# A change to a kernel

A Trainium2 kernel in raw Bass. Each change is traced through the code before it is run; then its result is given, and at the end why.

## The inputs

From the reference program:

~~~python
D_MODEL = 1024
BATCH = 1
SEQ = 1024
DEPTH = 2
N_A = DEPTH // 2
N_B = DEPTH - N_A
N_HEADS = 16
HEAD_DIM = D_MODEL // N_HEADS
CONV_WIDTH = 3
D_FF = ((8 * D_MODEL // 3 + 255) // 256) * 256
DILATED_GROUPS = ((128, 1), (512, 4), (2048, 16))
BLOCK = 128
EPS = 1e-6
kernel_name = "yoco_shortconv_dilated_alibi_trunk"
_drawn_inputs = setup_inputs
def setup_inputs(seed: int = 0) -> dict:
    key = jax.random.key(seed)
    ks = jax.random.split(key, 12)
    f32 = jnp.float32
    nrm = lambda k, shape, fan_in: jax.random.normal(k, shape, f32) * (fan_in ** -0.5)
    return {
        "x": jax.random.normal(ks[0], (BATCH, SEQ, D_MODEL), f32),
        "norm_g": 1.0 + 0.05 * jax.random.normal(ks[1], (DEPTH, 4, D_MODEL), f32),
        "conv_in_w": nrm(ks[2], (N_A, D_MODEL, 3 * D_MODEL), D_MODEL),
        "conv_w": nrm(ks[3], (N_A, CONV_WIDTH, D_MODEL), CONV_WIDTH),
        "conv_out_w": nrm(ks[4], (N_A, D_MODEL, D_MODEL), D_MODEL),
        "kv_norm_g": 1.0 + 0.05 * jax.random.normal(ks[5], (D_MODEL,), f32),
        "kv_w": nrm(ks[6], (D_MODEL, 2 * D_MODEL), D_MODEL),
        "q_w": nrm(ks[7], (N_B, D_MODEL, D_MODEL), D_MODEL),
        "o_w": nrm(ks[8], (N_B, D_MODEL, D_MODEL), D_MODEL),
        "ffn_in_w": nrm(ks[9], (DEPTH, D_MODEL, 2 * D_FF), D_MODEL),
        "ffn_out_w": nrm(ks[10], (DEPTH, D_FF, D_MODEL), D_FF),
    }
def setup_inputs(seed=0):
    import zlib
    import numpy as np
    out = dict(_drawn_inputs(seed))
    spreads = {}
    factors = {}
    for name, (base, spread) in spreads.items():
        noise = np.random.default_rng([zlib.crc32(name.encode()), seed]).standard_normal(out[name].shape)
        drawn = base * np.exp(spread * noise) if base else spread * noise
        out[name] = __import__('jax').numpy.asarray(drawn.astype(out[name].dtype))
    for name, factor in factors.items():
        out[name] = (out[name] * factor).astype(out[name].dtype)
    return out
~~~

## The kernel

This version passes the check below. Parts that the changes do not touch are left out, as marked.

~~~python
from contextlib import ExitStack
import numpy as np
import concourse.bass as bass
from concourse import mybir
F32 = mybir.dt.float32
F32R = mybir.dt.float32r
BF16 = mybir.dt.bfloat16
F16 = mybir.dt.float16
I32 = mybir.dt.int32
ALU = mybir.AluOpType
ACT = mybir.ActivationFunctionType
P = 128
HALF = 512
# ... lines 14 to 17 left out
SPLIT_RING = 3
CREDIT = 16
UP_AHEAD = 5
# ... lines 21 to 23 left out
PRODUCTS = 7
RIGHT_OF = (T3_X, B22_X, B11_X, B21_X, T1_X, T2_X, T4_X)
SUM_OF = {0: 0, 1: 3, 4: 1, 5: 2}
RAW_OF = {2: (0, 0), 3: (0, 1), 6: (1, 1)}
# ... lines 28 to 33 stand in the diff
SECOND_AT = (194, 212, 214, 160, 162, 164, 166)
# ... lines 35 to 47 left out
        self.count = len(rounds)
        self.at = {pm: q for q, pm in enumerate(rounds)}
# ... lines 50 to 83 left out
    def product(self, q):
        return self.order[q]
# ... lines 86 to 95 left out
        self.sem = sem
        self.start = {}
        total = CREDIT
        for ph in PHASES:
            self.start[ph] = total
            total += per_phase.get(ph, 0)
    def at(self, phase, count):
        return self.sem, count + self.start[phase]
def trunk(nc, x, norm_g, conv_in_w, conv_w, conv_out_w, kv_norm_g, kv_w, q_w, o_w,
          ffn_in_w, ffn_out_w, out):
    _, SEQ, D = x.shape
    TT = SEQ // P
    KT = D // P
    DFF = ffn_out_w.shape[1]
    FT = DFF // P
    HT = TT // 2
    HD = 64
    PAIRS = D // P
    STEPS = 2 * TT
    CHUNK = KT * P
    LEADS = 2 * 3 + HT
# ... lines 117 to 123 stand in the diff
        chunk0[ph] = total
        total += chunks.get(ph, 0)
    CHUNKS = total
    with ExitStack() as ctx:
        sem = lambda name: ctx.enter_context(nc.semaphore(name))
# ... lines 129 to 147 left out
        def at(kb, name, shape, dt=F32):
            return nc.alloc_sbuf_tensor_at(name, [P, *shape], dt, offset=base + int(kb * KB))
# ... lines 150 to 152 left out
        x_hi = at(48, "x_hi", [KT, SEQ], F32R)
        x_lo = at(80, "x_lo", [KT, SEQ], F32R)
        y_hi = at(0, "y_hi", [KT, SEQ], F32R)
        y_lo_end = at(32, "y_lo_end", [KT // 2, SEQ], F32R)
        mix_attn = at(16, "mix_attn", [2, KT, HALF])
        mix_of = {"norm1": [mix_conv[:, i, :, 1, :] for i in range(2)],
                  "norm3": [mix_attn[:, 1 - i] for i in range(2)]}
# ... lines 160 to 165 stand in the diff
        down_second = [at(kb, f"down_second{i}", [HALF]) for i, kb in enumerate(SECOND_AT)]
        raw_up = [at((144, 160)[i], f"raw_up{i}", [2, CHUNK]) for i in range(2)]
        xn = at(152, "xn", [2, D])
        y_lo_start = at(152, "y_lo_start", [KT // 2, SEQ], F32R)
# ... lines 170 to 174 left out
        up_split = at(168, "up_split", [PRODUCTS, 2, HALF], F32R)
        junk = at(192, "junk", [D], BF16)
        t4_tile = at(194, "t4_tile", [KT // 2, P])
        xr = at(196, "xr", [KT // 2, HALF])
# ... lines 179 to 185 stand in the diff
        second_up = at(198, "second_up", [HALF])
        third_gate = at(200, "third_gate", [HALF])
        gate2 = at(202, "gate2", [HALF])
# ... lines 189 to 214 left out
        def y_lo_rows(k):
            return (y_lo_start if k < KT // 2 else y_lo_end)[:, k % (KT // 2)]
# ... lines 217 to 224 left out
        psum = ctx.enter_context(nc.psum_tensor("banks", [P, 8, HALF], F32))
        bank = lambda b: psum[:, b, :]
        two_banks = lambda b: psum[:, b:b + 2, :].rearrange("p a c -> p (a c)")
        hid_spill = nc.dram_tensor("hid_spill", (7, FT // 2, P, HALF), F32, kind="Internal").ap()
# ... lines 229 to 234 stand in the diff
        mix_out = [sem(f"mix_out{i}") for i in range(2)]
        x_in = [sem(f"x_in{t}") for t in range(TT)]
# ... lines 237 to 242 left out
        def signal(name, **per_phase):
            return Signal(sem(name), per_phase)
        every_norm = {f"norm{i}": TT for i in range(5)}
        with_post = {f"norm{i}": TT for i in range(1, 5)}
# ... lines 247 to 261 stand in the diff
        s_done = signal("s_done", attn=STEPS * PAIRS)
        p_turned = signal("p_turned", attn=STEPS * PAIRS)
# ... lines 264 to 271 stand in the diff
        m5_taken = signal("m5_taken", **of_down(HT))
        m1_taken = signal("m1_taken", **of_down(HT))
        xn_first = signal("xn_first", norm2=HT)
        sq0_done = signal("sq0_done", conv_out=TT, oproj=TT, **of_down(HT))
# ... lines 276 to 285 stand in the diff
        lead_hi = signal("lead_hi", attn=LEADS)
# ... lines 287 to 294 left out
        lo_ready = signal("lo_ready", **chunks)
        u_done = signal("u_done", conv_in=2 * KT)
        mix_first = signal("mix_first", conv_out=TT, oproj=TT)
        mix_done = signal("mix_done", conv_out=TT, oproj=TT, down0=TT, down1=TT)
# ... lines 299 to 308 stand in the diff
        c21_done = signal("c21_done", **of_sets)
# ... lines 310 to 317 stand in the diff
        m4_added = signal("m4_added", **of_down(HT))
# ... lines 319 to 335 left out
# ... lines 336 to 341 stand in the diff
        left_gained = signal("left_gained", **of_down(HT))
        mean0_done = signal("mean0_done", conv_out=TT, oproj=TT, **of_down(HT))
        mean1_done = signal("mean1_done", **with_post)
        x_new = signal("x_new", **with_left)
# ... lines 346 to 352 stand in the diff
        def grant(eng, *signals):
            for s in signals:
                eng.sem_inc(s.sem, CREDIT)
        tile_of = lambda a, t: a[:, :, t * P:(t + 1) * P]
        by_tile = lambda a: a.rearrange("p (k c) -> p k c", c=P)
# ... lines 358 to 408 left out
        def token_bank(ph, half, t):
            i = t % HT
            if ph == "oproj" and not half and t < HT:
                return PROJ + t % 2
            return side_of(half) + (HT - 1 - i if half and t >= HT else i)
# ... lines 414 to 421 left out
        def up_part(ph, p, part):
            return up_split[:, UP_SLOTS[ph][p], part, :]
        def down_part(ph, q):
# ... lines 425 to 430 stand in the diff
            pool_last = [LOWED_POOL[ph].index((t, i)) + 1 for t in tiles if (t, i) in LOWED_POOL[ph]]
            dve_last = [LOWED_DVE[ph].index((t, i)) + 1 for t in tiles if (t, i) in LOWED_DVE[ph]]
            if pool_last:
                eng.wait_ge(*tc_lo_done.at(ph, max(pool_last)))
# ... lines 435 to 442 left out
        OF_MIXER = ("norm1", "norm3")
# ... lines 444 to 474 left out
        RUN = 3
# ... lines 476 to 480 left out
        ORDER = ((0, 0), (1, 0), (0, 1), (1, 1), (2, 0), (2, 1))
# ... lines 482 to 485 left out
        SCORE, PROB, OUT, TURN, PROJ = 0, 2, 4, 5, 6
        OPENING = ((0, 0), (1, 0), (0, 1), (2, 0), (1, 1), (2, 1))
# ... lines 488 to 497 left out
        def _(sp):
            def column_chunk(w, col):
                return w.rearrange("(k p) n -> p k n", p=P)[:, :, bass.ds(col, P)]
# ... lines 501 to 610 left out
            with nc.allow_non_contiguous_dma("per-feature gains and taps"):
                def load_x(t):
                    sp.dma_start(resid[:, t, :], x[0, t * P:(t + 1) * P, :]).then_inc(x_in[t], 16)
# ... lines 614 to 619 stand in the diff
                    load_x(t)
# ... lines 621 to 627 left out
                sp.dma_start(gains[:, 2, :], norm_g[1, 0].rearrange("(k p) -> p k", p=P)) \
# ... lines 629 to 641 stand in the diff
# ... lines 642 to 718 left out
        def _(pe):
# ... lines 720 to 803 left out
            def turn_lead(j):
# ... lines 805 to 808 left out
                for t in range(many):
                    for k in range(2):
                        mm = pe.transpose(lead_banks(j)[:, t, k, :],
                                          by_tile(resid[:, t0 + t, :])[:, 2 * q + k, :], ident[:])
                mm.then_inc(lead_turned.sem, 1)
            token_rows = {"conv_out": (lambda k: y_hi[:, k], y_lo_rows),
                          "oproj": (lambda k: x_hi[:, k], lambda k: x_lo[:, k])}
# ... lines 816 to 821 stand in the diff
                    pe.wait_ge(*xl_ready.at(norm_ph, HT - 1 if t < HT + 2 else HT))
# ... lines 823 to 862 left out
            def conv_in_product(g, pos):
                f = pos // 3
                weights(pos + 1, "conv_in", g * 6)
                def free(h):
                    if pos % 3 == 0:
                        pe.wait_ge(*u_done.at("conv_in", g * 4 + (2 * f - 1 + h)))
                    elif pos % 3 == 1:
                        pe.wait_ge(*ymul_done.at("conv_in", g * 4 + (2 * f - 1 + h)))
# ... lines 871 to 883 stand in the diff
# ... lines 884 to 956 left out
            def down_layer(ph, norm_ph, turning):
                up = ph.replace("down", "up")
                NP = plan.pairs
# ... lines 960 to 1092 left out
                        tile_chunk("oproj", "norm3", c, t)
# ... lines 1094 to 1180 left out
        @program.scalar
# ... lines 1182 to 1188 stand in the diff
                if n >= CHUNKS:
                    return
                s = n % RAW_RING
                if chunk0["attn"] <= n < chunk0["oproj"] + 2:
                    act.wait_ge(w_scaled.sem, moving + (n - chunk0["attn"] + 1
                                                        + w_scaled.start["attn"]))
                elif isinstance(moving, int):
# ... lines 1196 to 1202 stand in the diff
                elif n == chunk0["oproj"] + HT - 1:
                    for e in range(2):
                        act.wait_ge(k_stacked[e], 32 * PAIRS)
                elif n == chunk0["oproj"] + KT - 1:
                    act.wait_ge(*pv_done.at("attn", STEPS * PAIRS))
                if n > chunk0["oproj"] + KT + 1:
                    act.wait_ge(chunk_done.sem, n - SPLIT_RING + 1 + CREDIT)
                elif n < chunk0["oproj"] + HT:
                    act.wait_ge(chunk_done.sem, moving + (min(n - SPLIT_RING + 1, chunk0["oproj"]) + CREDIT))
                else:
                    act.wait_ge(chunk_done.sem, n - HT + 1 + CREDIT)
                act.copy(w_split(n)[:, 0, :], raw(n)).then_inc(hi_ready.sem, 1)
            def product(ph, h, a_count, n_count):
                if h == 0:
                    act.wait_ge(*half_done.at(ph, a_count))
                else:
                    act.wait_ge(*chunk_done.at(ph, n_count))
# ... lines 1220 to 1286 left out
            def norm0():
                _, _, _, lag_split = LAG["norm0"]
                for i in range(TT + lag_split):
                    if i in (TT // 2, TT // 2 + 2):
                        prepare((i - TT // 2) // 2)
                    if i < TT:
                        second_square("norm0", i)
                    if i >= lag_split:
                        high_part("norm0", i - lag_split)
# ... lines 1296 to 1418 left out
# ... lines 1419 to 1424 stand in the diff
                    if c == HT - 1:
# ... lines 1426 to 1447 stand in the diff
                up = ph.replace("down", "up")
                if q < DOWN_RING:
                    act.wait_ge(*up_done.at(up, PRODUCTS * (FT - 1) + 2 * (q + 1)))
# ... lines 1451 to 1682 left out
        def _(dve):
            grant(dve, lo_ready, u_done, tap_done, ymul_done, yl_done, mix_first, mix_done, x_new_right,
                  up_lo, u2_done, u3_done, c22_done, c21_done, c12_done, c11_done,
                  v_sum_done, hid1_done, hid2_done, mix_made,
# ... lines 1687 to 1693 stand in the diff
                    return
                dve.wait_ge(hi_ready.sem, moving + (n + 1 + CREDIT))
                dve.tensor_tensor(w_split(n)[:, 1, :], raw(n), f32(w_split(n)[:, 0, :]), ALU.subtract) \
                   .then_inc(lo_ready.sem, 1)
            def product(ph, h, a_count, n_count):
                if h == 0:
                    dve.wait_ge(*half_done.at(ph, a_count))
                else:
                    dve.wait_ge(*chunk_done.at(ph, n_count))
# ... lines 1703 to 1767 left out
            def right_added(ph, t):
# ... lines 1769 to 1771 left out
                dve.scalar_tensor_tensor(out=x_tile, in0=right(mixed(ph, t)),
                                         scalar=rstd1[:, t:t + 1], in1=x_tile,
                                         op0=ALU.mult, op1=ALU.add).then_inc(x_new_right.sem, 1)
            def whole_added(ph, t):
                dve.wait_ge(*mix_done.at(AFTER[ph], t + 1))
# ... lines 1777 to 1784 stand in the diff
            def normed(ph, t):
                dve.wait_ge(*rstd2_done.at(ph, t + 1))
                if ph in pres:
                    if ph == "norm0":
                        dve.wait_ge(*xt_turned.at(ph, t - 1))
                    ins = dve.scalar_tensor_tensor(out=xn_tile(ph, t), in0=by_tile(resid[:, t, :]),
                                                   scalar=rstd2[:, t:t + 1], in1=by_tile(g_pre[:]),
                                                   op0=ALU.mult, op1=ALU.mult)
                else:
                    ins = dve.tensor_scalar(xn_tile(ph, t), by_tile(resid[:, t, :]),
# ... lines 1795 to 1806 left out
            def norm0():
                _, _, lag_xn, lag_split = LAG["norm0"]
                dve.wait_ge(pre_in, 16 * pres["norm0"])
                for i in range(TT + lag_split):
                    if i == TT // 2 + 2:
                        prepare(0)
                        prepare(1)
                    if i >= lag_split:
                        low_part("norm0", i - lag_split)
                    if 0 <= i - lag_xn < TT:
                        normed("norm0", i - lag_xn)
# ... lines 1818 to 1946 left out
# ... lines 1947 to 1952 stand in the diff
# ... lines 1953 to 1955 left out
            dve.wait_ge(*xt_turned.at("norm0", TT))
# ... lines 1957 to 2005 stand in the diff
# ... lines 2006 to 2383 left out
# ... lines 2384 to 2390 stand in the diff
                step[0] += 1
                pool.wait_ge(*setup_step.at("norm0", step[0]))
# ... lines 2393 to 2409 left out
            def norm0():
                for t in range(TT):
                    inverse_root(square2, mean2, rstd2, t, sq2_done, mean2_done, rstd2_done, "norm0")
# ... lines 2413 to 2534 left out
            def weight_sums(ph, n, which=(0, 1, 2, 3)):
# ... lines 2536 to 2541 left out
                for i, (out_, a, b, op) in enumerate((
# ... lines 2543 to 2546 left out
                    if n:
                        pool.wait_ge(*up_lo.at(ph, PRODUCTS * (n - 1) + (1, 5, 6, 2)[i]))
                    if i >= 2:
                        pool.wait_ge(*summed.at(ph, 4 * n + i))
                    pool.tensor_tensor(weight_sum(out_), a, b, op).then_inc(summed.sem, 1)
# ... lines 2552 to 2558 stand in the diff
# ... lines 2559 to 2613 left out
~~~

## The check

Each version is built for the chip and then run in the instruction-level simulator with its race detector on. The run must end, and the outputs must be finite and agree with the reference within bounds. A version can fail by a data race, a semaphore race, a deadlock, NaN or inf, wrong values, a read of memory that it has not written, or a refusal by the build. The simulator fills memory that was never written with NaN and refuses most reads of bytes that still belong to an earlier tile. The race detector takes semaphore waits and drains, with what follows from them, as order. Queue order serves between TensorE's matmuls and transposes, except in the row-tile case below; on another engine it does not order a compute instruction's write after an earlier compute instruction's read, whatever the distance. It also counts as data races, when nothing orders them, two engines on one PSUM bank and 32-partition quadrant, reads included; two matmuls from different row tiles of one tiling mode into one bank and quadrant; and two Pool instructions in which different Q7 cores both read or both write the same 16 partitions, the cores being counted from each operand's start partition. A wait on an engine's compute instruction covers its earlier compute instructions. Most reads of SBUF or PSUM bytes last written under another tensor's name are refused, padding included.

## Change 1, to the kernel above

~~~diff
--- before.py
+++ after.py
@@ -28,6 +28,11 @@
 UP_BANKS = (3, 2, 6, 7, 0, 1, 4, 5)
 UP_SLOTS = {"up0": (2, 3, 4, 5, 0, 1, 6), "up1": (4, 5, 2, 3, 0, 1, 6)}
 DOWN_SLOTS = {"down0": (1, 2, 0), "down1": (2, 1, 0)}
+CT3, CB22, CB11, CB21, CT2, CT1, CT4 = range(7)
+CONV_SUM = {CT3: 0, CB22: 3, CT2: 2, CT1: 1}
+CONV_RAW = {CB11: (0, 0), CB21: (0, 1), CT4: (1, 1)}
+CONV_BANKS = (4, 5, 6, 7, 0, 1, 2, 3)
+CONV_PLAIN = 6
 M3, M5, M1, M4, M7, M2, M6 = range(7)
 DOWN_RING = 3
 DOWN_AT = (144, 148, 152, 156, 8, 12, 16, 20, 40, 44)
@@ -117,7 +122,8 @@
     assert SEQ == D == 1024 and FT % 2 == 0 and FT >= 4
     plan = DownPlan(FT // 2)
     QN = plan.count
-    chunks = {"conv_in": 3 * KT, "conv_out": 2 * KT, "attn": 3 * PAIRS, "oproj": 2 * KT}
+    CSETS = 3 * (KT // 2 - 1)
+    chunks = {"conv_in": CONV_PLAIN, "conv_out": 2 * KT, "attn": 3 * PAIRS, "oproj": 2 * KT}
     chunk0 = {}
     total = 0
     for ph in PHASES:
@@ -160,6 +166,11 @@
         acc_tile = [at(24 + 4 * t if t < HT else 196 + 4 * (t - HT), f"acc_tile{t}", [D])
                     for t in range(TT)]
         resid = at(112, "resid", [TT, D])
+        y_raw = at(112, "y_raw", [KT, SEQ])
+        t_raw = at(120, "t_raw", [3, KT // 2, HALF])
+        t_split = at(0, "t_split", [3, 2, KT // 2, HALF], F32R)
+        t1_low_sum = at(8, "t1_low_sum", [KT // 2, HALF])
+        t3_low_sum = at(40, "t3_low_sum", [KT // 2, HALF])
         raw_first = at(144, "raw_first", [RAW_RING, CHUNK])
         raw_second = at(160, "raw_second", [RAW_RING, CHUNK])
         down_raw = [at(kb, f"down_raw{i}", [2, HALF]) for i, kb in enumerate(DOWN_AT)]
@@ -179,7 +190,6 @@
         t3 = at(204, "t3", [KT // 2, HALF])
         g_pre = at(212, "g_pre", [D])
         c_gate = at(196, "c_gate", [2, HALF])
-        y = at(200, "y", [2, HALF])
         u = at(204, "u", [SEQ + 2])
         taps = at(209, "taps", [3, KT])
         first_up = at(196, "first_up", [HALF])
@@ -229,6 +239,7 @@
         x_spill = nc.dram_tensor("x_spill", (TT, P, D), F32, kind="Internal").ap()
         raw_in = [sem(f"raw_in{i}") for i in range(RAW_RING)]
         up_in = [sem(f"up_in{i}") for i in range(2)]
+        set_in = [sem(f"set_in{i}") for i in range(2)]
         hid_out = [sem(f"hid_out{i}") for i in range(2)]
         down_in = [sem(f"down_in{i}") for i in range(len(DOWN_AT))]
         second_in = [sem(f"second_in{i}") for i in range(len(SECOND_AT))]
@@ -247,15 +258,17 @@
         with_left = {"norm2": HT, "norm4": HT}
         with_pre = {f"norm{i}": TT for i in range(4)}
         turned = {**with_pre, "oturn": HT}
-        of_sets = {"up0": FT, "up1": FT}
+        of_sets = {"conv_in": CSETS, "up0": FT, "up1": FT}
+        of_products = {ph: PRODUCTS * n for ph, n in of_sets.items()}
+        of_ffn = {"up0": FT, "up1": FT}
         of_down = lambda n: {"down0": n, "down1": n}
         of_blocks = {"norm1": HT, "norm3": HT}
-        half_done = signal("half_done", conv_in=3 * KT, attn=3 * PAIRS)
+        half_done = signal("half_done", conv_in=CONV_PLAIN, attn=3 * PAIRS)
         chunk_done = signal("chunk_done", **chunks)
         tok_done = signal("tok_done", conv_out=4 * (HT - 1), oproj=4 * (HT - 1))
         down_done = signal("down_done", **of_down(QN))
         down_tile = signal("down_tile", **of_down((HT - 1) * 7))
-        up_done = signal("up_done", up0=PRODUCTS * FT, up1=PRODUCTS * FT)
+        up_done = signal("up_done", **of_products)
         xt_turned = signal("xt_turned", **turned)
         lead_turned = signal("lead_turned", attn=LEADS)
         v_turned = signal("v_turned", attn=2 * PAIRS)
@@ -264,8 +277,9 @@
         pv_done = signal("pv_done", attn=STEPS * PAIRS)
         o_turned = signal("o_turned", attn=STEPS * PAIRS)
         hi_ready = signal("hi_ready", **chunks)
-        c_done = signal("c_done", conv_in=2 * KT)
+        c_done = signal("c_done", conv_in=4)
         yh_done = signal("yh_done", conv_in=2 * KT)
+        t_hi_done = signal("t_hi_done", conv_in=4)
         mix_scaled = signal("mix_scaled", **with_left)
         down_hi = signal("down_hi", **of_down(2 * QN))
         m3_taken = signal("m3_taken", **of_down(HT))
@@ -276,10 +290,10 @@
         sq1_done = signal("sq1_done", **with_post)
         sq2_done = signal("sq2_done", **with_pre)
         xh_ready = signal("xh_ready", **turned)
-        up_hi = signal("up_hi", up0=PRODUCTS * FT, up1=PRODUCTS * FT)
+        up_hi = signal("up_hi", **of_products)
         s1_done = signal("s1_done", **of_sets)
-        silu1_done = signal("silu1_done", **of_sets)
-        silu2_done = signal("silu2_done", **of_sets)
+        silu1_done = signal("silu1_done", **of_ffn)
+        silu2_done = signal("silu2_done", **of_ffn)
         xr_done = signal("xr_done", **of_blocks)
         t3_hi_done = signal("t3_hi_done", **of_blocks)
         tc_hi_done = signal("tc_hi_done", norm1=3 * HT, norm3=3 * HT)
@@ -299,10 +313,13 @@
         tap_done = signal("tap_done", conv_in=6 * KT)
         ymul_done = signal("ymul_done", conv_in=2 * KT)
         yl_done = signal("yl_done", conv_in=2 * KT)
+        t_sum_done = signal("t_sum_done", conv_in=7)
+        t_lo_done = signal("t_lo_done", conv_in=4)
+        conv_used = signal("conv_used", conv_in=CSETS)
         x_new_right = signal("x_new_right", **with_post)
         xn_ready = signal("xn_ready", norm0=TT, norm1=TT, norm2=HT, norm3=TT)
         xl_ready = signal("xl_ready", **turned)
-        up_lo = signal("up_lo", up0=PRODUCTS * FT, up1=PRODUCTS * FT)
+        up_lo = signal("up_lo", **of_products)
         u2_done = signal("u2_done", **of_sets)
         u3_done = signal("u3_done", **of_sets)
         c22_done = signal("c22_done", **of_sets)
@@ -310,8 +327,8 @@
         c12_done = signal("c12_done", **of_sets)
         c11_done = signal("c11_done", **of_sets)
         v_sum_done = signal("v_sum_done", **of_sets)
-        hid1_done = signal("hid1_done", **of_sets)
-        hid2_done = signal("hid2_done", **of_sets)
+        hid1_done = signal("hid1_done", **of_ffn)
+        hid2_done = signal("hid2_done", **of_ffn)
         mix_made = signal("mix_made", up0=5 * FT // 2, up1=5 * FT // 2)
         down_lo = signal("down_lo", **of_down(2 * QN))
         dve_sum = signal("dve_sum", **of_down(plan.sums(QN - 1)))
@@ -336,6 +353,7 @@
         rden_done = signal("rden_done", attn=STEPS * PAIRS)
         o_done = signal("o_done", attn=STEPS * PAIRS)
         setup_step = signal("setup_step", norm0=3)
+        t3_sum_done = signal("t3_sum_done", conv_in=3 * KT // 2)
         gain_step = signal("gain_step", norm2=4)
         dist_ready = signal("dist_ready", attn=1)
         c12_sum = signal("c12_sum", **of_down(HT))
@@ -346,7 +364,7 @@
         rstd1_done = signal("rstd1_done", **with_post)
         mean2_done = signal("mean2_done", **with_pre)
         rstd2_done = signal("rstd2_done", **with_pre)
-        summed = signal("summed", up0=4 * FT, up1=4 * FT)
+        summed = signal("summed", conv_in=4 * CSETS, up0=4 * FT, up1=4 * FT)
         tc_lo_done = signal("tc_lo_done", norm1=6, norm3=8)
         tc_lo_dve = signal("tc_lo_dve", norm1=6, norm3=4)
         w_scaled = signal("w_scaled", attn=chunks["attn"] + 2)
@@ -425,6 +443,32 @@
             return down_split[:, DOWN_SLOTS[ph][q % DOWN_RING]]
         def weight_sum(i):
             return sums[:, i, :]
+        def token_block(m, part):
+            whole = (x_hi, x_lo)[part]
+            if m in (CT2, CT1, CT3):
+                return t_split[:, (CT2, CT1, CT3).index(m), part]
+            rows = slice(0, KT // 2) if m in (CB11, CT4) else slice(KT // 2, KT)
+            cols = slice(0, HALF) if m in (CB22, CT4) else slice(HALF, SEQ)
+            return whole[:, rows, cols]
+        def t_sum(m):
+            return t_raw[:, {CT1: 0, CT2: 1, CT3: 2, CT4: 2}[m]]
+        def conv_part(p, part):
+            return up_split[:, p, part, :]
+        def conv_raw(n):
+            return raw_up[(n + 1) % 2]
+        def conv_raw_landed(eng, n):
+            eng.wait_ge(set_in[(n + 1) % 2], 32 * (n // 2 + 1))
+        def conv_source(n, p):
+            if p in CONV_RAW:
+                row_of, inner = CONV_RAW[p]
+                return conv_raw(n)[:, row_of, inner * HALF:(inner + 1) * HALF]
+            return weight_sum(CONV_SUM[p])
+        def conv_feature(n):
+            return 2 * (n // 3 + 1) + (n % 3) % 2
+        CONV_TAKEN = {CT3: u3_done, CB22: c12_done, CB11: s1_done, CB21: c11_done, CT2: u2_done, CT1: c22_done,
+                      CT4: c21_done}
+        T_ORDER = (CT1, CT3, CT2, CT4)
+        Y_ORDER = [(k, h) for h in range(2) for k in range(KT)]
         def summed_at(ph, t, i):
             return SUMMED[ph].index((t, i)) + 1
         def sums_split(eng, ph, tiles, i):
@@ -614,6 +658,17 @@
                 def load_conv_in(pos, g):
                     f, part = pos // 3, (1, 2, 0)[pos % 3]
                     load((pos, g * 6), column_chunk(conv_in_w[0], g * (2 * P) + (part * D + f * P)))
+                def load_conv_set(n):
+                    if n == 1:
+                        sp.wait_ge(*lo_ready.at("conv_in", CONV_PLAIN))
+                    elif n:
+                        sp.wait_ge(*up_lo.at("conv_in", PRODUCTS * (n - 1)))
+                        sp.wait_ge(*summed.at("conv_in", 4 * (n - 1)))
+                    f = conv_feature(n)
+                    for i in range(2):
+                        col = (f + i) * P if n % 3 == 2 else (1 + i) * D + f * P
+                        sp.dma_start(by_tile(conv_raw(n)[:, i, :]), column_chunk(conv_in_w[0], col)) \
+                            .then_inc(set_in[(n + 1) % 2], 16)
                 load_x(0)
                 sp.dma_start(g_pre[:], row(norm_g[0, 0])).then_inc(pre_in, 16)
                 for t in range(1, TT // 2):
@@ -629,13 +684,20 @@
                     .then_inc(consts_in, 16)
                 sp.dma_start(gains[:, 0, :], kv_norm_g.rearrange("(k p) -> p k", p=P)) \
                     .then_inc(consts_in, 16)
-            for pos in range(2, 6):
+            for pos in range(2, 4):
                 load_conv_in(pos, 0)
-            with sp.Fori(1, KT // 2) as g:
-                for pos in range(6):
-                    load_conv_in(pos, g)
+            load_conv_set(0)
+            for pos in range(4, 6):
+                load_conv_in(pos, 0)
+            for n in range(1, CSETS):
+                load_conv_set(n)
+            sp.wait_ge(*up_lo.at("conv_in", PRODUCTS * (CSETS - 1)))
+            sp.wait_ge(*summed.at("conv_in", 4 * (CSETS - 1)))
             for c in range(2 * KT):
                 load_row_block("conv_out", conv_out_w[0], c)
+                for t in ((0, 1) if c == 5 else (2, 3, 4, 5, 6, 7) if c == 6 else ()):
+                    sp.wait_ge(*yl_done.at("conv_in", KT + t + 1))
+                    load_x(t)
             def load_projection(pos, g):
                 col = g * (2 * P) + (pos // 3) * P
                 src = (kv_w, kv_w, q_w[0])[pos % 3]
@@ -816,6 +878,12 @@
             def tile_chunk(ph, norm_ph, c, t):
                 half, q = c % KT // HT, c % HT
                 last = q == HT - 1
+                if ph == "conv_out" and t % HT == 0 and not half:
+                    pe.wait_ge(*yl_done.at("conv_in", t // HT * KT + 2 * (q + 1)))
+                if ph == "conv_out" and q == 0 and t < HT:
+                    k = max(k for k in range(PRODUCTS * CSETS)
+                            if CONV_BANKS[k % 8] == token_bank(ph, half, t))
+                    pe.wait_ge(*CONV_TAKEN[k % PRODUCTS].at("conv_in", k // PRODUCTS + 1))
                 w_of = w_split(chunk0[ph] + c)
                 a_hi, a_lo = token_rows[ph]
                 if q == 0 and t >= HT and half:
@@ -871,13 +939,29 @@
                     else:
                         pe.wait_ge(*c_done.at("conv_in", g * 4 + (2 * f + 1 + h)))
                 feature_product(w_split(pos), 2 * (pos % 2), free)
+            def conv_set_product(n, p):
+                k = PRODUCTS * n + p
+                pe.wait_ge(*up_lo.at("conv_in", k + 1))
+                if n == 0 and p in T_ORDER:
+                    pe.wait_ge(*t_lo_done.at("conv_in", T_ORDER.index(p) + 1))
+                if k in (4, 5):
+                    pe.wait_ge(*u_done.at("conv_in", k - 1))
+                elif k in (6, 7):
+                    pe.wait_ge(*ymul_done.at("conv_in", k - 3))
+                elif k >= 8:
+                    pe.wait_ge(*CONV_TAKEN[(k - 8) % PRODUCTS].at("conv_in", (k - 8) // PRODUCTS + 1))
+                passes = [(a, b, q) for a, b in ((0, 0), (0, 1), (1, 0)) for q in range(KT // 2)]
+                for i, (a, b, q) in enumerate(passes):
+                    mm = pe.matmul(bank(CONV_BANKS[k % 8]), conv_part(p, a)[:, q * P:(q + 1) * P],
+                                   token_block(p, b)[:, q, :],
+                                   start=(i == 0), stop=(i == len(passes) - 1))
+                mm.then_inc(up_done.sem, 1)
             opening("conv_in", "norm0")
-            for pos in range(2, 6):
+            for pos in range(2, CONV_PLAIN):
                 conv_in_product(0, pos)
-            with pe.Fori(1, KT // 2) as g:
-                for pos in range(6):
-                    conv_in_product(g, pos)
-            pe.wait_ge(*yl_done.at("conv_in", 2 * KT))
+            for n in range(CSETS):
+                for p in range(PRODUCTS):
+                    conv_set_product(n, p)
             token_product("conv_out", "norm1", 0)
             def up_product(ph, norm_ph, n, p):
                 pe.wait_ge(*up_lo.at(ph, PRODUCTS * n + p + 1))
@@ -1182,7 +1266,7 @@
         def _(act):
             grant(act, hi_ready, c_done, yh_done, sq0_done, mix_scaled, sq1_done, sq2_done, xh_ready,
                   up_hi, s1_done, silu1_done, silu2_done, down_hi, m3_taken, m5_taken, m1_taken,
-                  xn_first, xr_done, t3_hi_done,
+                  xn_first, xr_done, t3_hi_done, t_hi_done,
                   tc_hi_done, lead_hi, k_hi_done, q_hi_done, v_done, vv_hi, exp_done, ph_done, second_done,
                   o_scaled)
             def prepare(n, moving=0):
@@ -1196,7 +1280,9 @@
                     act.wait_ge(raw_in[s], 16 * (n // RAW_RING + 1))
                 else:
                     act.wait_ge(raw_in[s], moving * (16 // RAW_RING) + 16 * (n // RAW_RING + 1))
-                if n == chunk0["attn"] + 1:
+                if 0 <= n - chunk0["conv_out"] < SPLIT_RING:
+                    act.wait_ge(*up_done.at("conv_in", PRODUCTS * (CSETS - 1) + 2 * (n - chunk0["conv_out"] + 1)))
+                elif n == chunk0["attn"] + 1:
                     act.wait_ge(*down_done.at("down0", QN - 2))
                 elif n == chunk0["attn"] + 2:
                     act.wait_ge(*down_done.at("down0", QN))
@@ -1419,6 +1505,9 @@
             def token_product(ph, norm_ph, first):
                 for c in range(first, KT - 1):
                     prepare(chunk0[ph] + c + 2)
+                    if ph == "conv_out" and c < HT:
+                        for i in range(max(2, 4 * c), 4 * c + 4):
+                            y_high(i)
                     if c == HT:
                         act.wait_ge(*chunk_done.at(ph, c + 1))
                         act.dma_start(g_pre[:], row(norm_g[0, 2])).then_inc(pre_in, 16)
@@ -1426,22 +1515,67 @@
                         for t in range(HT):
                             first_square(ph, t)
                 mixer_norm(ph, norm_ph)
-            norm0()
-            with act.Fori(0, KT // 2) as g:
-                for pos in range(6):
+            def t_high(m):
+                if m == CT3:
+                    act.wait_ge(*t3_sum_done.at("conv_in", 3 * KT // 2))
+                else:
+                    act.wait_ge(*t_sum_done.at("conv_in", {CT1: 3, CT2: 5, CT4: 7}[m]))
+                if m == CT4:
+                    act.wait_ge(*half_done.at("conv_in", CONV_PLAIN))
+                act.copy(token_block(m, 0), t_sum(m)).then_inc(t_hi_done.sem, 1)
+            def conv_high(k):
+                n, p = divmod(k, PRODUCTS)
+                if p in CONV_RAW:
+                    conv_raw_landed(act, n)
+                else:
+                    act.wait_ge(*summed.at("conv_in", 4 * n + CONV_SUM[p] + 1))
+                if n:
+                    act.wait_ge(*up_done.at("conv_in", k - PRODUCTS + 1))
+                else:
+                    act.wait_ge(*chunk_done.at("conv_in", min(CONV_PLAIN - 2 + p // 2, CONV_PLAIN)))
+                act.copy(conv_part(p, 0), conv_source(n, p)).then_inc(up_hi.sem, 1)
+            def y_high(i):
+                k, h = Y_ORDER[i]
+                act.wait_ge(*ymul_done.at("conv_in", 4 * (k // 2 + 1)))
+                act.wait_ge(*up_done.at("conv_in", PRODUCTS * (CSETS - 1) + (CT2 if k < HT else CT1) + 1))
+                cols = slice(h * HALF, (h + 1) * HALF)
+                act.copy(y_hi[:, k, cols], y_raw[:, k, cols]).then_inc(yh_done.sem, 1)
+            def conv_in():
+                for pos in range(CONV_PLAIN):
                     f = pos // 3
-                    prepare(pos + 2, g * 6)
-                    for h in range(2):
-                        if pos % 3 == 0:
-                            product("conv_in", h, g * 6 + (pos + 1), g * 6 + (pos + 1))
-                            act.wait_ge(*u_done.at("conv_in", g * 4 + (2 * f - 1 + h)))
+                    if pos + 2 < CONV_PLAIN:
+                        prepare(pos + 2)
+                    if pos == 2:
+                        for m in T_ORDER[:3]:
+                            t_high(m)
+                    if pos % 3 == 0:
+                        for h in range(2):
+                            product("conv_in", h, pos + 1, pos + 1)
+                            act.wait_ge(*u_done.at("conv_in", 2 * f - 1 + h))
                             act.copy(c_gate[:, h, :], bank(2 * (pos % 2) + h)) \
                                 .then_inc(c_done.sem, 1)
-                        elif pos % 3 == 2:
-                            act.wait_ge(*ymul_done.at("conv_in", g * 4 + (2 * f + 1 + h)))
-                            act.copy(y_hi[:, g * 2 + f, h * HALF:(h + 1) * HALF], y[:, h, :]) \
-                                .then_inc(yh_done.sem, 1)
-            act.wait_ge(*u_done.at("conv_in", 2 * KT))
+                conv_high(0)
+                conv_high(1)
+                conv_high(2)
+                conv_high(3)
+                t_high(CT4)
+                conv_high(4)
+                for k in range(PRODUCTS * CSETS):
+                    n, p = divmod(k, PRODUCTS)
+                    if k + UP_AHEAD < PRODUCTS * CSETS:
+                        conv_high(k + UP_AHEAD)
+                    if p == CB11:
+                        act.wait_ge(*up_done.at("conv_in", k + 1))
+                        if n:
+                            act.wait_ge(*conv_used.at("conv_in", n))
+                        else:
+                            act.wait_ge(*u_done.at("conv_in", 4))
+                        act.copy(first_up[:], bank(CONV_BANKS[k % 8])).then_inc(s1_done.sem, 1)
+                prepare(chunk0["conv_out"])
+                prepare(chunk0["conv_out"] + 1)
+                y_high(0)
+                y_high(1)
+            conv_in()
             act.dma_start(g_post[:], row(norm_g[0, 1])).then_inc(post_in, 16)
             token_product("conv_out", "norm1", 0)
             def split_high(ph, q):
@@ -1687,7 +1821,7 @@
                   down_lo, dve_sum, m4_added, c11_sum, c21_sum, c22_part, c22_sum, t3_done, t3_lo_done, tc_done, tc_lo_dve, xn_ready,
                   xl_ready, table_step, bias_ready, slope_ready,
                   lead_lo, k_lo_done, q_lo_done, vv_lo, max_done, pl_done, sum_done,
-                  rden_done, o_done)
+                  rden_done, o_done, t_sum_done, t_lo_done, conv_used)
             f32 = lambda a: a.bitcast(F32)
             def prepare(n, moving=0):
                 if n >= CHUNKS:
@@ -1777,8 +1911,8 @@
                 if ph in OF_MIXER:
                     dve.wait_ge(*mix_first.at(AFTER[ph], t + 1))
                 dve.wait_ge(*rstd1_done.at(ph, t + 1))
-                if ph == "norm3":
-                    dve.wait_ge(x_in[t], 32)
+                if ph in OF_MIXER:
+                    dve.wait_ge(x_in[t], 32 if ph == "norm1" else 48)
                 dve.scalar_tensor_tensor(out=by_tile(resid[:, t, :]), in0=mixed(ph, t),
                                          scalar=rstd1[:, t:t + 1], in1=by_tile(resid[:, t, :]),
                                          op0=ALU.mult, op1=ALU.add).then_inc(x_new_right.sem, 1)
@@ -1947,6 +2081,9 @@
             def token_product(ph, norm_ph, first):
                 for c in range(first, KT - 1):
                     prepare(chunk0[ph] + c + 2)
+                    if ph == "conv_out" and c < HT:
+                        for i in range(max(2, 4 * c), 4 * c + 4):
+                            y_low(i)
                     if c == HT - 1:
                         dve.wait_ge(post_in, 16 * posts[norm_ph])
                         for t in range(HT):
@@ -1957,49 +2094,159 @@
             dve.memset(u[:, 0:2], 0.0).then_inc(table_step.sem, 1)
             dve.wait_ge(consts_in, 16 * 5)
             dve.wait_ge(*table_step.at("conv_in", 0))
-            def conv_in(first, y_low):
-                with dve.Fori(0, KT // 4) as g:
-                    for pos in range(6):
-                        f = pos // 3
-                        prepare(6 * first + pos + 2, g * 6)
-                        tap = lambda j: taps[:, j, bass.ds(g * 2 + (2 * first + f), 1)]
-                        n = 6 * first + pos + 1
-                        for h in range(2):
-                            count = g * 4 + (4 * first + 2 * f + 1 + h)
-                            if pos % 3 == 1:
-                                dve.wait_ge(*c_done.at("conv_in", count))
-                                product("conv_in", h, g * 6 + n, g * 6 + n)
-                                dve.tensor_tensor(u[:, h * HALF + 2:(h + 1) * HALF + 2],
-                                                  c_gate[:, h, :], bank(2 * (pos % 2) + h), ALU.mult) \
-                                   .then_inc(u_done.sem, 1)
-                                dve.wait_ge(*u_done.at("conv_in", count))
-                                dve.wait_ge(*yh_done.at("conv_in", g * 4 + (4 * first + 2 * f - 1 + h)))
-                                for j in range(3):
-                                    ux = u[:, h * HALF + j:(h + 1) * HALF + j]
-                                    if j == 0:
-                                        ins = dve.tensor_scalar(y[:, h, :], ux, tap(0), None, ALU.mult)
-                                    else:
-                                        dve.wait_ge(*tap_done.at("conv_in", g * 12 + (12 * first + 6 * f
-                                                                                      + 3 * h + j)))
-                                        ins = dve.scalar_tensor_tensor(
-                                            out=y[:, h, :], in0=ux, scalar=tap(j), in1=y[:, h, :],
-                                            op0=ALU.mult, op1=ALU.add)
-                                    ins.then_inc(tap_done.sem, 1)
-                            elif pos % 3 == 2:
-                                product("conv_in", h, g * 6 + n, g * 6 + n)
-                                dve.wait_ge(*tap_done.at("conv_in", g * 12 + (12 * first + 6 * f
-                                                                              + 3 * h + 3)))
-                                dve.tensor_tensor(y[:, h, :], y[:, h, :], bank(2 * (pos % 2) + h),
-                                                  ALU.mult).then_inc(ymul_done.sem, 1)
-                        if pos % 3 == 2:
-                            for h in range(2):
-                                cols = slice(h * HALF, (h + 1) * HALF)
-                                dve.wait_ge(*yh_done.at("conv_in", g * 4 + (4 * first + 2 * f + 1 + h)))
-                                dve.tensor_tensor(y_low[:, g * 2 + f, cols], y[:, h, :],
-                                                  f32(y_hi[:, g * 2 + (2 * first + f), cols]),
-                                                  ALU.subtract).then_inc(yl_done.sem, 1)
-            conv_in(0, y_lo_start)
-            conv_in(KT // 4, y_lo_end)
+            def t_step(ins):
+                ins.then_inc(t_sum_done.sem, 1)
+                t_steps[0] += 1
+                dve.wait_ge(*t_sum_done.at("conv_in", t_steps[0]))
+            t_steps = [0]
+            b12 = [f32(a)[:, 0:KT // 2, 0:HALF] for a in (x_hi, x_lo)]
+            b11, b21, b22 = ([f32(token_block(m, part)) for part in range(2)] for m in (CB11, CB21, CB22))
+            def t1_sum():
+                t_step(dve.tensor_tensor(t_sum(CT1), b12[0], b11[0], ALU.subtract))
+                t_step(dve.tensor_tensor(t1_low_sum[:], b12[1], b11[1], ALU.subtract))
+                t_step(dve.tensor_tensor(t_sum(CT1), t_sum(CT1), t1_low_sum[:], ALU.add))
+            def t2_sum():
+                t_step(dve.tensor_tensor(t_sum(CT2), b22[0], t_sum(CT1), ALU.subtract))
+                t_step(dve.tensor_tensor(t_sum(CT2), t_sum(CT2), b22[1], ALU.add))
+            def t4_sum():
+                t_step(dve.tensor_tensor(t_sum(CT4), b21[0], t_sum(CT2), ALU.subtract))
+                t_step(dve.tensor_tensor(t_sum(CT4), t_sum(CT4), b21[1], ALU.add))
+            def t_low(m):
+                dve.wait_ge(*t_hi_done.at("conv_in", T_ORDER.index(m) + 1))
+                dve.tensor_tensor(token_block(m, 1), t_sum(m), f32(token_block(m, 0)), ALU.subtract) \
+                   .then_inc(t_lo_done.sem, 1)
+            def conv_low(k):
+                n, p = divmod(k, PRODUCTS)
+                dve.wait_ge(*up_hi.at("conv_in", k + 1))
+                dve.tensor_tensor(conv_part(p, 1), conv_source(n, p), f32(conv_part(p, 0)), ALU.subtract) \
+                   .then_inc(up_lo.sem, 1)
+            def conv_taps(f, h):
+                y_half = y_raw[:, f, h * HALF:(h + 1) * HALF]
+                for j in range(3):
+                    ux = u[:, h * HALF + j:(h + 1) * HALF + j]
+                    tap = taps[:, j, f:f + 1]
+                    if j == 0:
+                        dve.wait_ge(*u_done.at("conv_in", 2 * f + 1 + h))
+                        ins = dve.tensor_scalar(y_half, ux, tap, None, ALU.mult)
+                    else:
+                        dve.wait_ge(*tap_done.at("conv_in", 6 * f + 3 * h + j))
+                        ins = dve.scalar_tensor_tensor(out=y_half, in0=ux, scalar=tap, in1=y_half,
+                                                       op0=ALU.mult, op1=ALU.add)
+                    ins.then_inc(tap_done.sem, 1)
+            def gated(f, h, gate):
+                y_half = y_raw[:, f, h * HALF:(h + 1) * HALF]
+                dve.wait_ge(*tap_done.at("conv_in", 6 * f + 3 * h + 3))
+                dve.tensor_tensor(y_half, y_half, gate, ALU.mult).then_inc(ymul_done.sem, 1)
+            def conv_plain(pos, h):
+                f = pos // 3
+                product("conv_in", h, pos + 1, pos + 1)
+                if pos % 3 == 1:
+                    dve.wait_ge(*c_done.at("conv_in", 2 * f + 1 + h))
+                    dve.tensor_tensor(u[:, h * HALF + 2:(h + 1) * HALF + 2],
+                                      c_gate[:, h, :], bank(2 * (pos % 2) + h), ALU.mult) \
+                       .then_inc(u_done.sem, 1)
+                    conv_taps(f, h)
+                else:
+                    gated(f, h, bank(2 * (pos % 2) + h))
+            def conv_sums(n, p):
+                k = PRODUCTS * n + p
+                product_of = lambda q: bank(CONV_BANKS[(PRODUCTS * n + q) % 8])
+                if p == CT2:
+                    dve.wait_ge(*up_done.at("conv_in", k + 1))
+                    dve.wait_ge(*s1_done.at("conv_in", n + 1))
+                    dve.tensor_tensor(second_up[:], first_up[:], product_of(CT2), ALU.add) \
+                       .then_inc(u2_done.sem, 1)
+                    dve.wait_ge(*u2_done.at("conv_in", n + 1))
+                    dve.tensor_tensor(third_gate[:], second_up[:], product_of(CT3), ALU.add) \
+                       .then_inc(u3_done.sem, 1)
+                    dve.tensor_tensor(first_up[:], first_up[:], product_of(CB21), ALU.add) \
+                       .then_inc(c11_done.sem, 1)
+                elif p == CT1:
+                    dve.wait_ge(*up_done.at("conv_in", k + 1))
+                    dve.wait_ge(*u3_done.at("conv_in", n + 1))
+                    dve.tensor_tensor(second_up[:], second_up[:], product_of(CT1), ALU.add) \
+                       .then_inc(v_sum_done.sem, 1)
+                    dve.tensor_tensor(gate2[:], third_gate[:], product_of(CT1), ALU.add) \
+                       .then_inc(c22_done.sem, 1)
+                    dve.wait_ge(*v_sum_done.at("conv_in", n + 1))
+                    dve.tensor_tensor(second_up[:], second_up[:], product_of(CB22), ALU.add) \
+                       .then_inc(c12_done.sem, 1)
+                elif p == CT4:
+                    dve.wait_ge(*up_done.at("conv_in", k + 1))
+                    dve.wait_ge(*c22_done.at("conv_in", n + 1))
+                    dve.tensor_tensor(third_gate[:], third_gate[:], product_of(CT4), ALU.add) \
+                       .then_inc(c21_done.sem, 1)
+            def conv_use(n):
+                f = conv_feature(n)
+                if n % 3 == 2:
+                    f -= f % 2
+                    dve.wait_ge(*c12_done.at("conv_in", n + 1))
+                    gated(f, 0, second_up[:])
+                    dve.wait_ge(*c11_done.at("conv_in", n + 1))
+                    gated(f, 1, first_up[:])
+                    gated(f + 1, 0, gate2[:])
+                    dve.wait_ge(*c21_done.at("conv_in", n + 1))
+                    dve.wait_ge(*tap_done.at("conv_in", 6 * (f + 1) + 6))
+                    y_half = y_raw[:, f + 1, HALF:]
+                    dve.tensor_tensor(y_half, y_half, third_gate[:], ALU.mult).then_inc(ymul_done.sem, 1)
+                    dve.sem_inc(conv_used.sem, 1)
+                    return
+                dve.wait_ge(*c12_done.at("conv_in", n + 1))
+                dve.tensor_tensor(u[:, 2:HALF + 2], second_up[:], gate2[:], ALU.mult).then_inc(u_done.sem, 1)
+                dve.wait_ge(*c11_done.at("conv_in", n + 1))
+                dve.wait_ge(*c21_done.at("conv_in", n + 1))
+                dve.tensor_tensor(u[:, HALF + 2:], first_up[:], third_gate[:], ALU.mult) \
+                   .then_inc(u_done.sem, 1)
+                conv_taps(f, 0)
+                dve.wait_ge(*u_done.at("conv_in", 2 * f + 2))
+                dve.sem_inc(conv_used.sem, 1)
+            def y_low(i):
+                k, h = Y_ORDER[i]
+                cols = slice(h * HALF, (h + 1) * HALF)
+                dve.wait_ge(*yh_done.at("conv_in", i + 1))
+                dve.tensor_tensor(y_lo_rows(k)[:, cols], y_raw[:, k, cols], f32(y_hi[:, k, cols]),
+                                  ALU.subtract).then_inc(yl_done.sem, 1)
+            def conv_in():
+                prepare(2)
+                prepare(3)
+                conv_plain(1, 0)
+                conv_plain(1, 1)
+                dve.wait_ge(*xl_ready.at("norm0", TT))
+                t1_sum()
+                prepare(4)
+                conv_plain(2, 0)
+                conv_plain(2, 1)
+                t2_sum()
+                prepare(5)
+                for m in T_ORDER[:3]:
+                    t_low(m)
+                t4_sum()
+                conv_plain(4, 0)
+                conv_low(0)
+                conv_low(1)
+                conv_plain(4, 1)
+                conv_low(2)
+                conv_low(3)
+                conv_plain(5, 0)
+                t_low(CT4)
+                conv_plain(5, 1)
+                conv_low(4)
+                for k in range(PRODUCTS * CSETS):
+                    n, p = divmod(k, PRODUCTS)
+                    if k + UP_AHEAD < PRODUCTS * CSETS:
+                        conv_low(k + UP_AHEAD)
+                    if n and p == 0:
+                        conv_use(n - 1)
+                    elif n and p == 1 and n % 3:
+                        conv_taps(conv_feature(n - 1), 1)
+                    if n == CSETS - 1 and p == CT1:
+                        prepare(chunk0["conv_out"])
+                    conv_sums(n, p)
+                prepare(chunk0["conv_out"] + 1)
+                y_low(0)
+                y_low(1)
+                conv_use(CSETS - 1)
+            conv_in()
             token_product("conv_out", "norm1", 0)
             def split_low(ph, q):
                 dve.wait_ge(*down_hi.at(ph, 2 * (q + 1)))
@@ -2384,7 +2631,7 @@
         def _(pool):
             grant(pool, setup_step, gain_step, dist_ready, mean0_done, mean1_done, rstd1_done, x_new,
                   mean2_done, rstd2_done, summed, tc_lo_done, w_scaled, c12_sum,
-                  left_gained)
+                  left_gained, t3_sum_done)
             step = [0]
             def setup(ins):
                 ins.then_inc(setup_step.sem, 1)
@@ -2552,7 +2799,35 @@
             def up_layer(ph):
                 for n in range(1, FT):
                     weight_sums(ph, n)
+            def conv_t3_sum():
+                parts = [[token_block(CB22, part).bitcast(F32), whole.bitcast(F32)[:, 0:KT // 2, 0:HALF]]
+                         for part, whole in ((0, x_hi), (1, x_lo))]
+                pool.wait_ge(*xl_ready.at("norm0", TT))
+                pool.wait_ge(*xn_ready.at("norm0", TT))
+                done = 0
+                for k in range(KT // 2):
+                    for out_, a, b, op in ((t_sum(CT3), *parts[0], ALU.subtract),
+                                           (t3_low_sum, *parts[1], ALU.subtract),
+                                           (t_sum(CT3), t_sum(CT3), t3_low_sum, ALU.add)):
+                        pool.tensor_tensor(out_[:, k, :], a[:, k, :], b[:, k, :], op).then_inc(t3_sum_done.sem, 1)
+                        done += 1
+                        pool.wait_ge(*t3_sum_done.at("conv_in", done))
+            def conv_weight_sums(n):
+                a11, a12 = (conv_raw(n)[:, 0, i * HALF:(i + 1) * HALF] for i in range(2))
+                a21, a22 = (conv_raw(n)[:, 1, i * HALF:(i + 1) * HALF] for i in range(2))
+                conv_raw_landed(pool, n)
+                for i, (a, b, op) in enumerate(((a11, a21, ALU.subtract), (a21, a22, ALU.add),
+                                                (weight_sum(1), a11, ALU.subtract),
+                                                (a12, weight_sum(2), ALU.subtract))):
+                    if n:
+                        pool.wait_ge(*up_lo.at("conv_in", PRODUCTS * (n - 1) + (CT3, CT1, CT2, CB22)[i] + 1))
+                    if i >= 2:
+                        pool.wait_ge(*summed.at("conv_in", 4 * n + i))
+                    pool.tensor_tensor(weight_sum(i), a, b, op).then_inc(summed.sem, 1)
             norm0()
+            conv_t3_sum()
+            for n in range(CSETS):
+                conv_weight_sums(n)
             mixer_norm("conv_out", "norm1")
             def scale_chunk(c, moving=0):
                 n = chunk0["attn"] + c
~~~

### Trace

Step 1. The hunks in order.
- Constants: seven conv products, their sums, raw pieces and banks; `CONV_PLAIN = 6`, and `CSETS` is 9.
- Buffers: `y_raw` (112 KB, 32 KB), `t_raw` (120, 24 KB), `t_split` (0, 48 KB), `t1_low_sum` (8), `t3_low_sum` (40). `y` is removed.
- Semaphores: `set_in`, `t_hi_done`, `t_sum_done`, `t_lo_done`, `conv_used` and `t3_sum_done` are added; several others gain conv_in counts.
- Helpers: `token_block`, `t_sum`, `conv_raw`, `conv_source`, `conv_feature`, `CONV_TAKEN`.
- SP: two chunk loads per set, and a second `load_x` per tile.
- PE: `conv_set_product`, and bank and y waits in `tile_chunk`.
- ACT: `t_high`, `conv_high`, `y_high`, `conv_in`.
- DVE: sums, splits, taps, gating, `conv_use`, `y_low`; the x_in wait becomes 32 or 48.
- Pool: `conv_t3_sum`, `conv_weight_sums`.

Step 2. Is the algebra right? Token "column 1" is `HALF:SEQ` (CB11, CB21) and column 2 is `0:HALF` (CB22). T1 = B12-B11, T2 = B22-T1, T3 = B22-B12, T4 = B21-T2. The weights are a11-a21, a21+a22, that second sum minus a11, and a12 minus the third. U2 = P(B11)+P(T2); U3 adds P(T3); C22 = U3+P(T1); C12 = U2+P(T1)+P(B22); C21 = U3+P(T4); C11 = P(B11)+P(B21). These are Winograd's forms with the sign of T4 turned and added. `u[:, 2:HALF+2]` takes `second_up*gate2`, which is C12*C22, tokens 0 to 511. The values agree.

Step 3. Features: n=0 gives f=2, n=1 gives 3, n=2 gives the pair 2,3; n=6,7,8 give 6, 7 and 6,7. For `n % 3 == 2` the columns are `f*P` and `(f+1)*P`, part 0; otherwise parts 1 and 2. That matches the order `(1, 2, 0)` of `load_conv_in`.

Step 4. PSUM banks: k=0..3 use banks 4 to 7, k=4..7 use 0 to 3, and k=8 returns to bank 4. At k=4,5 `u_done` 3 and 4 free banks 0 and 1 (pos 4); at k=6,7 `ymul_done` 3 and 4 free banks 2 and 3 (pos 5). From k=8, `CONV_TAKEN` of k-8 is waited. CT1 is read for v_sum and then for gate2, and `c22_done` sits on the later read, so it covers both. This closes.

Step 5. Does `y_raw` over `resid` break anything? Feature 0 lies on tile 0. `conv_plain(1, 0)` waits for a product whose transposes came after xn was made, so the norm0 reads are over. The reload `load_x(t)` waits `yl_done` KT+t+1, the h=1 entry of feature t in `Y_ORDER`, which follows both reads of that row. x_in then stands at 32 for norm1 and 48 for norm3, as the new wait says.

Step 6. `t_split`: CT2 at 0-16 KB, CT1 at 16-32, CT3 at 32-48. `y_hi` rows 0-3 cover CT2 and rows 4-7 cover CT1; `y_high` waits the last CT2 product for k<4 and the last CT1 product otherwise. `t1_low_sum` (8-16) is CT2's low part, and `t_step` waits out its read before `t_low(CT2)`. `t3_low_sum` (40-48) is CT3's low part; ACT waits all 12 `t3_sum_done` counts before the high copy, and DVE waits that copy. Closed.

Step 7. CT4 overwrites x_hi and x_lo rows 0-3, columns 0:HALF. `t_high(CT4)` waits `half_done` 6, the last plain product over those columns; the T1 and T3 reads precede through t_hi. Closed.

Step 8. `t_sum(m)` uses `{CT1: 0, CT2: 1, CT3: 2, CT4: 2}`, so CT3 and CT4 share `t_raw[:, 2]` at 136-144 KB. Who orders the reuse? Pool writes CT3 there, ACT reads it in `t_high(CT3)`, and DVE reads it in `t_low(CT3)`. The write is the first line of `t4_sum`: `t_step(dve.tensor_tensor(t_sum(CT4), b21[0], t_sum(CT2), ALU.subtract))`.
The DVE order is:
- `prepare(5)`;
- `t_low(CT1)`: waits t_hi_done 1, raises t_lo_done to 1;
- `t_low(CT3)`: waits t_hi_done 2, reads `t_raw[:, 2]`, raises t_lo_done to 2;
- `t_low(CT2)`: waits t_hi_done 3, raises t_lo_done to 3;
- `t4_sum`: writes `t_raw[:, 2]`.
ACT's read is covered, since t_hi_done 2 was waited. For DVE's own read, the only later wait before the write is t_hi_done 3. ACT raises that after t_sum_done 5, which `t2_sum` reached before any `t_low`, so it says nothing about `t_low(CT3)`. Nothing on DVE waits for t_lo_done 2, and the `t_step` wait stands after the write. By the check, queue order on DVE does not order a write after an earlier read. The two accesses are unordered on every schedule.

Step 9. Does CT2's slot share the trouble? `t_raw[:, 1]` is next written as `y_raw` features 4 and 5, long after the PE waited t_lo_done and DVE waited up_done. It does not.

Step 10. `conv_used` comes from `dve.sem_inc`. For n%3 of 0 or 1, `dve.wait_ge(*u_done.at("conv_in", 2 * f + 2))` precedes it, so the reads of `first_up` are over. For n%3 = 2 the last mults raise ymul_done, nothing waits for it, and then `dve.sem_inc(conv_used.sem, 1)` follows. The waits inside (c11, c21, tap_done) are for earlier instructions. The Trainium skill's PSUM page says that an increment on a sequencer-only instruction is no completion signal, because earlier instructions have only been dispatched. At n=3 ACT waits conv_used 3 and writes `first_up`, while `gated(f, 1, first_up[:])` of n=2 may still be reading it. Its other wait, up_done 24, needs conv_low(23), issued at k=18, before `conv_use(2)` at k=21. This is a second possible race, dependent on how `sem_inc` is modelled.

Step 11. `u` rewritten by `conv_use(1)` after `conv_taps(2, 1)`: the waits on c12_done, c11_done and c21_done for n=1 are on DVE instructions; c21 is issued at k=13, after the taps at k=8, and covers them before `u[:, HALF+2:]` is written. Closed.

Step 12. raw_up: set n+1 waits up_lo 7n and summed 4n, with n one set back in the same slot; up_lo implies ACT's reads, and summed implies Pool's. n=1 waits lo_ready 6. The hidden lines of `load` and `raw` are not judged. Operands are SBUF for Pool and at most one PSUM input for DVE, so they are legal.

Step 13. Weighing: nothing printed points to a build refusal, a deadlock or wrong algebra. Step 8 gives a write after a read on DVE over `t_raw[:, 2]` with no wait between, certain on every schedule and early in conv_in; step 10 comes later. The forecast is a data race.

Verdict before the run: it fails with a data race (chance of passing: 6 in 100).

### Result

The version deadlocked.

~~~text
DeadlockException: Deadlock detected!
simulate(): machine quiescent with 17 timeline(s) still parked — deadlock:
  core 0 I-12873: parked on SemWait { wait: SyncWait { sync_type: semaphore, id: 100, ant_name: Some("raw_in0"), wait_mode: sem_ge_imm, wait_value: Some(32), wait_reg: None }, receive_overhead_ns: 4 }
  core 0 I-158: parked on SemWait { wait: SyncWait { sync_type: semaphore, id: 189, ant_name: Some("lo_ready"), wait_mode: sem_ge_imm, wait_value: Some(17), wait_reg: None }, receive_overhead_ns: 0 }
  core 0 I-16921: parked on SemWait { wait: SyncWait { sync_type: semaphore, id: 246, ant_name: Some("rstd2_done"), wait_mode: sem_ge_imm, wait_value: Some(17), wait_reg: None }, receive_overhead_ns: 11 }
  core 0 I-1734: parked on SemWait { wait: SyncWait { sync_type: semaphore, id: 200, ant_name: Some("xn_ready"), wait_mode: sem_ge_imm, wait_value: Some(17), wait_reg: None }, receive_overhead_ns: 12 }
  core 0 I-22542: parked on SemWait { wait: SyncWait { sync_type: semaphore, id: 171, ant_name: Some("sq2_done"), wait_mode: sem_ge_imm, wait_value: Some(17), wait_reg: None }, receive_overhead_ns: 35 }
[cut]
~~~

## Trying a fix

The printed part of the cut message has I-22542 waiting for sq2_done 17, I-16921 for rstd2_done 17 and I-1734 for xn_ready 17: credit 16 plus one, the first norm0 tile. ACT's hunk deletes `norm0()`, which calls `second_square` and `prepare(0)`, `prepare(1)`. Its `conv_in()` therefore opens with `prepare(2)`, likely I-12873 at raw_in0 32. The load behind that likely waits for lo_ready 17 (I-158), which needs chunk 0 split. No step found this; Pool keeps its call. ACT needs the call before `conv_in()`. The same rewrite dropped ACT's u_done wait before the g_post load; it returns as ymul_done 16, behind the last gate reads. Steps 8 and 10 name races that the stall hides; waits for t_lo_done 2 and for the set's last ymul_done close them.

~~~diff
--- before.py
+++ after.py
@@ -1576,5 +1576,7 @@
                 y_high(0)
                 y_high(1)
+            norm0()
             conv_in()
+            act.wait_ge(*ymul_done.at("conv_in", 2 * KT))
             act.dma_start(g_post[:], row(norm_g[0, 1])).then_inc(post_in, 16)
             token_product("conv_out", "norm1", 0)
@@ -2190,4 +2192,5 @@
                     y_half = y_raw[:, f + 1, HALF:]
                     dve.tensor_tensor(y_half, y_half, third_gate[:], ALU.mult).then_inc(ymul_done.sem, 1)
+                    dve.wait_ge(*ymul_done.at("conv_in", 2 * f + 4))
                     dve.sem_inc(conv_used.sem, 1)
                     return
@@ -2221,4 +2224,5 @@
                 for m in T_ORDER[:3]:
                     t_low(m)
+                dve.wait_ge(*t_lo_done.at("conv_in", 2))
                 t4_sum()
                 conv_plain(4, 0)
~~~

ACT again squares the norm0 tiles and splits chunks 0 and 1, so all five printed waits can be met. The added counts exist: t_lo_done 2 is raised earlier on DVE, 2 * f + 4 gives ymul_done 8, 12 and 16, and `conv_use(8)` needs only y_high(0) and y_high(1), which ACT issues before its wait. Left-out buffer addresses and x_in waits could still hide an overlap or race, so a pass is only somewhat likelier than not. Chance of passing: 57 in 100.

The patched version passed the check.

The run confirms that the repaired trunk passes; it was not run on a chip. The patch cures the fault: the restored `norm0()` is its only added line that raises semaphores, and an added wait cannot release a stall. The waits on t_lo_done and ymul_done close steps 8 and 10, but no run tested them alone. The g_post wait guesses at a left-out address and holds ACT's later work behind the last gating. "needs only y_high(0) and y_high(1)" is false: `conv_use(8)` also awaits c12_done, c11_done and c21_done.

## Why change 1 failed

The deciding rule comes from the code: a wait can never be met when the call that raised its count is gone and every later increment of that semaphore stands behind the stall. Before the change, ACT's own call ran the squares that Pool and DVE depend on. The body of `second_square` is left out; that it raises `sq2_done` is read from ACT's `grant` of that semaphore and from the message. A chip would hang too, and the Trainium skill's page on hangs lists unsatisfiable semaphore waits as a cause.

The trace in hindsight. Step 1 failed: it recorded for ACT only "`t_high`, `conv_high`, `y_high`, `conv_in`" and passed over the deleted `norm0()`. Step 13's "nothing printed points to ... a deadlock" assumed that ACT still ran its norm. Pool's call was printed, and tracing who raises the `sq2_done` passed to `inverse_root` would have shown the loss.

Step 8's missing order is real in the code, and the patched version adds `dve.wait_ge(*t_lo_done.at("conv_in", 2))`. Its place was not reached in the failing run, so it could not be the first fault. Step 10 is also answered in the patched version, by a wait on `ymul_done` before `conv_used` is raised; whether the check would have reported either was not run.

Step 12 misstates the slot: `(n + 1) % 2` makes set n+1 share with set n-1. The waits at 7n and 4n do cover set n-1.

To carry over. When a change replaces an engine's main sequence, list every removed call on that engine and find who now raises each semaphore it used to raise, starting with those the other engines still wait on, before looking for races further down.
